# A change to a kernel

A Trainium2 kernel in raw Bass. Each change is traced through the code before it is run; then its result is given, and at the end why.

## The inputs

From the reference program:

~~~python
D_MODEL = 1024
BATCH = 1
SEQ = 256
DEPTH = 2
GRID_W = 64
CTX_LEN = 256
EPS = 1e-6
N_MOD = 9
DN_HEADS = 4
DN_HEAD_DIM = 128
DN_WIDTH = DN_HEADS * DN_HEAD_DIM
CONV_WIDTH = 3
DN_CHUNK = 64
DIFF_HEADS = 4
DIFF_QK_DIM = 64
DIFF_V_DIM = 2 * DIFF_QK_DIM
DIFF_WIDTH = DIFF_HEADS * DIFF_V_DIM
Q_BLOCK = 128
ROPE_BASE = 10000.0
RET_HEADS = 8
RET_KEY_DIM = D_MODEL // RET_HEADS
RET_VALUE_DIM = 2 * RET_KEY_DIM
RET_V_WIDTH = RET_HEADS * RET_VALUE_DIM
RET_CHUNK = 64
D_FF = 2816
N_AB_LAYERS = (DEPTH + 1) // 2
N_RET_LAYERS = DEPTH // 2
AB_SIZES = [DN_WIDTH] * 4 + [2 * DN_HEADS] * 2 + [DIFF_WIDTH] * 3
AB_IN = sum(AB_SIZES)
RET_SIZES = [RET_HEADS * RET_KEY_DIM] * 2 + [RET_V_WIDTH] * 2
RET_IN = sum(RET_SIZES)
kernel_name = "hybrid_deltanet_diffattn_retention_macaron_dit"
F32 = jnp.float32
~~~

The reference program's inputs, by name, type and shape:

~~~text
x: float32 [1, 256, 1024]
c: float32 [1, 1024]
ctx: float32 [1, 256, 1024]
c_ctx: float32 [1024]
ada_w: float32 [2, 1024, 9216]
ada_b: float32 [2, 9216]
norm_w: float32 [2, 3, 1024]
final_norm_w: float32 [1024]
ffn_w_in: float32 [2, 2, 1024, 5632]
ffn_w_out: float32 [2, 2, 2816, 1024]
ab_w_in: float32 [1, 1024, 3600]
ab_conv_w: float32 [1, 3, 1536]
dn_A_log: float32 [1, 2, 4]
dn_dt_bias: float32 [1, 2, 4]
dn_norm_w: float32 [1, 128]
diff_lambda: float32 [1, 4, 64]
diff_subln_w: float32 [1, 128]
ab_w_out: float32 [1, 1024, 1024]
ret_w_in: float32 [1, 1024, 6144]
ret_decay_logit: float32 [1, 2, 8]
ret_w_out: float32 [1, 2048, 1024]
~~~

## The kernel

This version passes the check below. Parts that the changes do not touch are left out, as marked.

~~~python
import math
import numpy as np
import concourse.bass as bass
from concourse import mybir
F32 = mybir.dt.float32
F32R = mybir.dt.float32r
BF16 = mybir.dt.bfloat16
ALU = mybir.AluOpType
ACT = mybir.ActivationFunctionType
AX = mybir.AxisListType
P = 128
D = 1024
KD = D // P
SEQ = 256
T = 2 * SEQ
# ... lines 16 to 23 left out
CTX, LAT = slice(0, SEQ), slice(SEQ, T)
NEG = -1.0e30
LEVELS = 7
C_ID, C_ONE, C_TRIF, C_TRIB, C_CUTF, C_CUTB, C_ROTD, C_ROTR = range(8)
# ... lines 28 to 70 left out
        self.sem, self.n, self.i, self.k = sem, 0, 0, 0
    def inc(self, instruction, by=1):
# ... lines 73 to 86 left out
def build(nc, a):
    sems = {}
    def sem(name):
        if name not in sems:
            sems[name] = nc.alloc_semaphore(name)
        return sems[name]
# ... lines 93 to 102 left out
    x, _ = put("x", [P, KD, T])
    h_parts, at_h = put("h_parts", [P, 2, KD, T], F32R)
    h_lo, h_hi = h_parts[:, 0], h_parts[:, 1]
    w_raw = [put(f"w_raw{i}", [P, 2048])[0] for i in range(2)]
    w_hi, w_lo = [None, None], [None, None]
    w_hi[0], at_ring = put("w_hi0", [P, 2048], F32R)
    w_lo[0], _ = put("w_lo0", [P, 2048], F32R)
    w_hi[1], _ = put("w_hi1", [P, 2048], F32R)
    w_lo[1], _ = put("w_lo1", [P, 2048], F32R)
    ada_w, at_ada = put("ada_w", [P, 2, D])
    silu_c, _ = put("silu_c", [P, 2, D])
    ada_product, _ = put("ada_product", [P, D], BF16)
    at_r = cursor[0]
    cursor[0] += 72 * 1024
    sil, at_sil = put("sil", [P, 2, T])
    prod, at_prod = put("prod", [P, 2, T])
    const, _ = put("const", [P, NCONST])
    mcol, _ = put("mcol", [P, 2, NADA])
    mbias, _ = put("mbias", [P, NADA])
    norm_g, _ = put("norm_g", [P, 7, KD])
    mod, _ = put("mod", [P, 6, 3, 2, KD])
    mod_tmp, _ = put("mod_tmp", [P, 2, KD])
    conv_w, _ = put("conv_w", [P, 12, 3])
    vecs, _ = put("vecs", [P, 8])
    gate_in, _ = put("gate_in", [P, 2, 32])
    small, _ = put("small", [P, 512])
    hid_parts, _ = put("hid_parts", [P, 2, FA, T], F32R, at=at_r)
    hid_lo, hid_hi = hid_parts[:, 0], hid_parts[:, 1]
    ada0, _ = put("ada0", [P, KD, D], at=at_r)
    c_cols = small[:, 440:440 + 2 * KD]
    KB = 1024
    dn, _ = put("dn", [P, 4, DNH, T], at=at_r)
    df, _ = put("df", [P, 3 * DFH, T], at=at_r + 32 * KB)
    df_v, _ = put("df_v", [P, NT, DFH, P], at=at_r + 56 * KB)
    df_o, _ = put("df_o", [P, NT, DFH, P], at=at_r + 64 * KB)
    k_tok, _ = put("k_tok", [P, NT, DNH, P], at=at_r + 32 * KB)
    v_tok, _ = put("v_tok", [P, NT, DNH, P], at=at_r + 40 * KB)
    dn_sq, _ = put("dn_sq", [P, 2, DNH, T], at=at_r + 48 * KB)
# ... lines 141 to 143 left out
    for c in range(2):
        s0 = spots[10 * c:10 * c + 10]
# ... lines 146 to 159 left out
    levels, _ = put("levels", [P, LEVELS * P], at=at_r + 64 * KB)
    g_sums, _ = put("g_sums", [P, 3, 32], at=at_r + 68 * KB)
    g_rest, _ = put("g_rest", [P, 2, 32], at=at_r + 68 * KB + 512)
    g_exps, _ = put("g_exps", [P, 2, 32], at=at_r + 69 * KB)
    dn_o, _ = put("dn_o", [P, NT, DNH, P], at=at_r + 16 * KB)
    y_dn, _ = put("y_dn", [P, DNH, T], at=at_r)
    o_sq, _ = put("o_sq", [P, NT * DNH, P], at=at_r + 8 * KB)
    df_sq, _ = put("df_sq", [P, NT * DFH, P], at=at_r)
    y_df, _ = put("y_df", [P, DFH, T], at=at_h + 24 * KB)
    rq, _ = put("rq", [P, RH, SEQ], at=at_r)
    rk, _ = put("rk", [P, RH, T], at=at_r + 8 * KB)
    rv, _ = put("rv", [P, NT, 2 * D], at=at_r + 24 * KB)
    rg, _ = put("rg", [P, 16, SEQ], at=at_r + 56 * KB)
    ry_span, _ = put("ry_span", [P, 4, 16, SEQ], F32R, at=at_r + 8 * KB)
    ry_parts = ry_span[:, 0:4:3]
    ry_lo, ry_hi = ry_span[:, 0], ry_span[:, 3]
    rc, _ = put("rc", [P, 12 * SEQ], at=at_ada)
# ... lines 177 to 180 left out
    r_square, _ = put("r_square", [P, 2 * SEQ], at=at_h + 28 * KB)
    ps = nc.alloc_psum_tensor("ps", [P, 8, 512], F32)
    NRM = 4
    def c_(i):
        return const[:, i * P:(i + 1) * P]
    ident, ones = c_(C_ID), c_(C_ONE)
    def over(ap, n):
        return ap.unsqueeze(1).to_broadcast([P, n, ap.shape[1]])
    def spread(ap, n):
        return ap.unsqueeze(2).to_broadcast([P, ap.shape[1], n])
    runs = []
    def run(name, n, elems, source):
        s0 = sum(r[2] for r in runs)
# ... lines 194 to 206 left out
    run("diff", 6, 2048, tiles("w_ab", 0))
# ... lines 208 to 213 left out
    run("retq", 4, 2048, tiles("w_ret", 0))
    run("retk", 4, 2048, tiles("w_ret", 4))
# ... lines 216 to 219 left out
    R = {r[0]: r for r in runs}
    STEPS = sum(r[2] for r in runs)
    ELEMS = [r[3] for r in runs for _ in range(r[2])]
    def walk(eng, name, body, tallies=(), skip=0, unrolled=False):
        _, s0, n, _, _ = R[name]
# ... lines 225 to 227 left out
        if looped >= 2:
# ... lines 229 to 236 left out
            first = skip + 2 * looped
        else:
            first = skip
# ... lines 240 to 245 left out
    step_done = sem("step_done")
    acc_free = sem("acc_free")
# ... lines 248 to 251 left out
    sq_ready = sem("sq_ready")
    sq_added = sem("sq_added")
    ssq_done = sem("ssq_done")
    root_done = sem("root_done")
    inverse_done = sem("inverse_done")
    rstd_done = sem("rstd_done")
    mod_ready = sem("mod_ready")
# ... lines 259 to 261 left out
    h_lo_done = sem("h_lo_done")
    ada_ready = [sem(f"ada_ready{i}") for i in range(2)]
    ada_dot = sem("ada_dot")
# ... lines 265 to 271 stand in the diff
        for part, nf in (("a", FA), ("b", FB)):
            ups_before[f"up{j}{part}"] = count
            count += nf
    RESIDENT = 9
    ADA_SHIFT = KD
    ADA_START = 2 * KD
    c_loaded, x_loaded = sem("c_loaded"), sem("x_loaded")
    ada0_ready, ada0_done = [sem(f"ada0_ready{k}") for k in range(KD)], sem("ada0_done")
    def sp_program(sp):
# ... lines 281 to 294 left out
        for name, s0, n, elems, source in runs:
# ... lines 296 to 300 left out
            first = 0
            if s0 == 0:
                load(0, 0, 0, wait=False)
                load(1, 1, 1, wait=False)
                first = 2
# ... lines 306 to 313 left out
        for half in range(2):
# ... lines 315 to 319 left out
    def pool_program(pool):
        def tile(t, slot, wait=True):
            if wait:
                pool.wait_ge(ada_dot, 2 * t - 2)
            index = t if isinstance(t, int) and t < ADA_SHIFT else t - ADA_START + ADA_SHIFT
# ... lines 325 to 339 left out
    def split_hi(act, s, slot, elems):
        act.wait_ge(raw_ready[slot], 8 * (s - slot) + 16)
        if not (isinstance(s, int) and s < 2):
            act.wait_ge(step_done, s - 1)
        act.activation(w_hi[slot][:, 0:elems], w_raw[slot][:, 0:elems], ACT.Copy).then_inc(hi_ready, 1)
    def act_up(act, name, cols):
        n = cols.stop - cols.start
        u0 = ups_before[name] - ups_before["up3a"]
        def body(s, slot, r, ahead):
            act.wait_ge(step_done, s + 1)
# ... lines 350 to 352 left out
            else:
                act.activation(sil[:, slot, 0:n], ps[:, 2 * slot, cols], ACT.Silu).then_inc(silu_done, 1)
            if ahead:
                split_hi(act, s + 2, slot, ahead)
            act.wait_ge(acc_free, s + 3)
            if cols == LAT:
                act.activation(sil[:, slot, 0:n], sil[:, slot, 0:n], ACT.Silu).then_inc(silu_done, 1)
# ... lines 360 to 362 left out
        walk(act, name, body, unrolled=cols == LAT)
    def act_plain(act, name):
        def body(s, slot, r, ahead):
            if ahead:
# ... lines 367 to 375 stand in the diff
            if r >= 2:
                act.wait_ge(ssq_done, r - 1)
        elif not (isinstance(r, int) and r < 2):
            act.wait_ge(sq_added, adds_before(norm) + r - 2)
        out = sil[:, 0, 0:n] if norm != "n00" and isinstance(r, int) and r == 0 else prod[:, slot, 0:n]
        act.activation(out, x[:, bass.ds(r, 1), cols].rearrange("p a n -> p (a n)"),
# ... lines 382 to 390 stand in the diff
                split_hi(act, s + 2, slot, ahead)
# ... lines 392 to 397 stand in the diff
        act.activation(norm_columns(norm, t0, 0), ps[:, NRM, t0:NT], ACT.Sqrt, bias=vecs[:, 2:3],
                       scale=scale).then_inc(root_done, 1)
    def act_modulate(act, norm):
        k, base_c = norms.index(norm), chunks_before[norm]
        def one(c, b):
            act.wait_ge(normed, base_c + c + 1)
            if not (isinstance(c, int) and base_c + c < 2):
                act.wait_ge(h_lo_done, base_c + c - 1)
            for st, cols in live(norm):
                last = act.activation(sil[:, b, cols], prod[:, b, cols], ACT.Identity,
                                      bias=mod[:, k, 1, st, bass.ds(c, 1)], scale=mod[:, k, 0, st, bass.ds(c, 1)])
            last.then_inc(shifted, 1)
            act.wait_ge(shifted, base_c + c + 1)
            cols = streams_of(norm)
            act.activation(h_hi[:, bass.ds(c, 1), cols].rearrange("p a n -> p (a n)"), sil[:, b, cols],
                           ACT.Copy).then_inc(h_hi_done, 1)
        one(0, 0)
        one(1, 1)
        with act.Fori(0, (KD - 2) // 2) as i:
            for b in range(2):
                one(2 * i + 2 + b, b)
# ... lines 419 to 421 left out
        return ((1, LAT),) if norm in ("n12", "fin") else ((0, CTX), (1, LAT))
    ALL = slice(0, T)
    def scalar_program(act):
# ... lines 425 to 434 left out
        split_hi(act, 1, 1, ELEMS[1])
        act_modulate(act, "n00")
        act_up(act, "up0a", ALL)
# ... lines 438 to 461 stand in the diff
        act_modulate(act, "n12")
        act_up(act, "up3a", LAT)
        act_plain(act, "down3a")
# ... lines 465 to 468 left out
    def split_lo(dve, s, slot, elems):
        dve.wait_ge(hi_ready, s + 1)
        dve.tensor_tensor(w_lo[slot][:, 0:elems], w_raw[slot][:, 0:elems], w_hi[slot][:, 0:elems].bitcast(F32),
                          ALU.subtract).then_inc(lo_ready, 1)
    def ada_tile(dve, t, slot):
        dve.wait_ge(ada_ready[slot], 8 * ((t if isinstance(t, int) and t < ADA_SHIFT else t - ADA_START + ADA_SHIFT) - slot) + 16)
        for st in range(2):
            if not (isinstance(t, int) and t == 0 and st == 0):
                dve.wait_ge(ada_dot, 2 * t + st)
            dve.scalar_tensor_tensor(out=ada_product[:], in0=ada_w[:, slot, :], scalar=1.0, in1=silu_c[:, st, :],
                                     op0=ALU.mult, op1=ALU.mult, accum_out=mcol[:, st, bass.ds(t, 1)]) \
               .then_inc(ada_dot, 1)
    ada_next = [0]
    def dve_up(dve, name, cols, ada):
        u0, t0 = ups_before[name], ada_next[0]
        n = cols.stop - cols.start
        def body(s, slot, r, ahead):
            if cols == LAT:
                dve.wait_ge(lat_copied, u0 - ups_before["up3a"] + r + 1)
                parts = sil[:, slot, :].rearrange("p (u t) -> p u t", u=2)
                dve.tensor_tensor(parts, ps[:, 2 * slot:2 * slot + 2, LAT], parts, ALU.add).then_inc(acc_free, 1)
# ... lines 490 to 495 left out
            else:
# ... lines 497 to 499 left out
                dve.tensor_tensor(prod[:, slot, 0:n], sil[:, slot, 0:n], ps[:, 2 * slot + 1, cols], ALU.mult) \
                   .then_inc(acc_free, 1)
# ... lines 502 to 504 left out
            dve.tensor_tensor(hid_lo[:, bass.ds(r, 1), cols].rearrange("p a n -> p (a n)"), prod[:, slot, 0:n],
                              hid_hi[:, bass.ds(r, 1), cols].rearrange("p a n -> p (a n)").bitcast(F32),
                              ALU.subtract).then_inc(hidden_lo, 1)
            for q in range(ada):
                ada_tile(dve, t0 + ada * r + q, (t0 + q) % 2)
        walk(dve, name, body, skip=2)
        ada_next[0] += ada * R[name][2]
    def dve_down(dve, name, norm_gate, streams, ada, norm=None):
# ... lines 513 to 524 stand in the diff
                if n and streams is not BOTH:
                    order_v.inc(last)
                    order_v.wait_by(dve)
                last = dve.scalar_tensor_tensor(out=xc, in0=ps[:, 2 * slot, cols],
                                                scalar=mod[:, k, 2, st, bass.ds(r, 1)], in1=xc,
                                                op0=ALU.mult, op1=ALU.add)
# ... lines 531 to 542 stand in the diff
        def bias(m):
            return over(mbias[:, t + m * KD:t + (m + 1) * KD], 2)
        dve.wait_ge(ada_dot, 2 * (t + 3 * KD)) if norm != "n00" else None
        order_v.inc(dve.tensor_tensor(mod_tmp[:], mcol[:, :, t + KD:t + 2 * KD], bias(1), ALU.add))
        order_v.wait_by(dve)
        order_v.inc(dve.scalar_tensor_tensor(out=mod[:, k, 0], in0=mod_tmp[:], scalar=1.0,
                                             in1=over(norm_g[:, k, :], 2), op0=ALU.add, op1=ALU.mult))
        dve.tensor_tensor(mod[:, k, 1], mcol[:, :, t:t + KD], bias(0), ALU.add).then_inc(mod_ready, 1)
        order_v.wait_by(dve)
    def dve_gate(dve, norm):
# ... lines 553 to 556 left out
        order_v.wait_by(dve)
        order_v.inc(dve.tensor_scalar(mod[:, k, 2], mod_tmp[:], 1.0 if k % 3 == 1 else 0.5, None, ALU.mult))
        order_v.wait_by(dve)
    def norm_columns(norm, t0, at):
# ... lines 561 to 571 stand in the diff
        def normalise(c, b):
            if not (isinstance(c, int) and base_c + c < 2):
                dve.wait_ge(shifted, base_c + c - 1)
            dve.tensor_tensor(prod[:, b, cols], flat(x, c), ps[:, NRM, cols], ALU.mult).then_inc(normed, 1)
        def lo_part(c, b):
            dve.wait_ge(h_hi_done, base_c + c + 1)
            dve.tensor_tensor(flat(h_lo, c), sil[:, b, cols], flat(h_hi, c).bitcast(F32), ALU.subtract) \
               .then_inc(h_lo_done, 1)
        normalise(0, 0)
        normalise(1, 1)
        with dve.Fori(0, (KD - 2) // 2) as i:
            for b in range(2):
                lo_part(2 * i + b, b)
                normalise(2 * i + 2 + b, b)
        lo_part(KD - 2, 0)
        lo_part(KD - 1, 1)
        dve.wait_ge(h_lo_done, base_c + KD)
    BOTH = ((0, CTX), (1, LAT))
    ONLY = ((1, LAT),)
    def vector_program(dve):
        dve.memset(vecs[:, 2:3], EPS).then_inc(sem("eps_set"), 1)
        dve.memset(vecs[:, 3:4], 0.0).then_inc(sq_added, 1)
        for slot in range(2):
            dve.memset(sil[:, slot], 0.0).then_inc(acc_free, 1)
# ... lines 596 to 607 left out
        ada_next[0] = ADA_START
        dve.wait_ge(ada_dot, 2 * ADA_START)
        dve_mod(dve, "n00")
        dve_modulate(dve, "n00")
        dve_up(dve, "up0a", ALL, 2)
# ... lines 613 to 646 stand in the diff
        dve_mod(dve, "n12")
        dve_inverse(dve, "n12", 2)
        dve_modulate(dve, "n12")
        dve_gate(dve, "n12")
        dve_up(dve, "up3a", LAT, 0)
        dve_down(dve, "down3a", "n12", ONLY, 0)
# ... lines 653 to 659 stand in the diff
            if c % (KD // 2) == KD // 2 - 1:
                last.then_inc(sem("out_ready"), 1)
    def products(pe, out, slot, off, nk, rhs_hi, rhs_lo, first=True, last=True):
        for k in range(nk):
            hi = w_hi[slot][:, off + k * P:off + (k + 1) * P]
            lo = w_lo[slot][:, off + k * P:off + (k + 1) * P]
            pe.matmul(out, lo, rhs_hi(k), start=first and k == 0, stop=False)
            pe.matmul(out, hi, rhs_lo(k), start=False, stop=False)
            mm = pe.matmul(out, hi, rhs_hi(k), start=False, stop=last and k == nk - 1)
        return mm
    def pe_ready(pe, s):
        pe.wait_ge(lo_ready, s + 1)
        pe.wait_ge(acc_free, s + 1)
    def joint_products(pe, out, slot, off, parts, start, stop):
        pe.matmul(out, w_hi[slot][:, off:off + P], parts, start=start, stop=stop, skip_group_check=True)
        return pe.matmul(out[:, LAT], w_lo[slot][:, off:off + P], parts[:, 1], start=False, stop=stop,
                         skip_group_check=True)
    def pair_products(pe, s, slot, cols, norm=None):
        pe_ready(pe, s)
        for k in range(KD if norm else 0):
            pe.wait_ge(h_lo_done, chunks_before[norm] + k + 1)
            for u in range(2):
                if cols == LAT:
                    mm = joint_products(pe, ps[:, 2 * slot + u, :], slot, u * D + k * P, h_parts[:, :, k, LAT],
                                        k == 0, k == KD - 1)
                else:
                    mm = products(pe, ps[:, 2 * slot + u, cols], slot, u * D + k * P, 1, lambda _: h_hi[:, k, cols],
                                  lambda _: h_lo[:, k, cols], k == 0, k == KD - 1)
        for u in range(0 if norm else 2):
            for k in range(KD if cols == LAT else 0):
                mm = joint_products(pe, ps[:, 2 * slot + u, :], slot, u * D + k * P, h_parts[:, :, k, LAT],
                                    k == 0, k == KD - 1)
            if cols != LAT:
                mm = products(pe, ps[:, 2 * slot + u, cols], slot, u * D, KD,
                              lambda k: h_hi[:, k, cols], lambda k: h_lo[:, k, cols])
# ... lines 695 to 700 stand in the diff
        for t in range(t0, NT):
# ... lines 702 to 710 stand in the diff
            for k in range(nk):
                if up and isinstance(r, int) and r == 0 and k == nk - 1:
                    pe.wait_ge(hidden_lo, up)
                if ready and isinstance(r, int) and r == 0:
                    ready(k)
                whi = w_hi[slot][:, k * P:(k + 1) * P]
                wlo = w_lo[slot][:, k * P:(k + 1) * P]
                if cols == LAT:
                    mm = joint_products(pe, ps[:, 2 * slot, :], slot, k * P, parts(k), k == 0, k == nk - 1)
                    continue
                lo, hi = parts(k)[:, 0], parts(k)[:, 1]
                pe.matmul(ps[:, 2 * slot, cols], wlo, hi, start=k == 0, stop=False)
                pe.matmul(ps[:, 2 * slot, cols], whi, lo, start=False, stop=False)
# ... lines 724 to 736 stand in the diff
                           start=True, stop=True)
        mm.then_inc(rstd_done, 1)
    def pe_ffn(pe, j, cols, of, norm, t0):
        for part, nf in (("a", FA), ("b", FB)):
# ... lines 741 to 744 left out
    def tensor_program(pe):
        pe.wait_ge(x_loaded, 32)
        for r in range(KD):
            pe.wait_ge(sq_ready, r + 1)
            pe_ssq(pe, "n00", r, prod[:, r % 2], 0).then_inc(ssq_done, 1)
        pe.wait_ge(c_silu, 1)
        for k in range(KD):
            pe.wait_ge(ada0_ready[k], 16)
            for n in range(KD):
                mm = pe.matmul(ps[:, 5, 2 * n:2 * n + 2], ada0[:, k, n * P:(n + 1) * P],
                               c_cols[:, 2 * k:2 * k + 2], start=k == 0 and n == 0, stop=k == KD - 1,
                               skip_group_check=True)
# ... lines 757 to 763 stand in the diff
                pe_merge(pe)
# ... lines 765 to 775 stand in the diff
        pe_rstd(pe, "n12", 2)
        pe_ffn(pe, 3, LAT, "n12", "fin", 2)
        pe_rstd(pe, "fin", 2)
# ... lines 779 to 782 left out
    gates, _ = put("gates", [P, 12, 32])
    ab_tok, G_Y, G_ABS, G_EXP, G_S, G_S2, G_POLY, G_OUT = (gates[:, n, :] for n in range(8))
    log_decay, beta, g_tmp = gates[:, 8, :], gates[:, 9, :], gates[:, 10, :]
    ab_raw, _ = put("ab_raw", [P, NT, 16])
    qk_inv = small[:, 460:492].rearrange("p (w t h) -> p w t h", w=2, t=NT)
    qk_root = small[:, 16:48].rearrange("p (w t h) -> p w t h", w=2, t=NT)
    attn_s, _ = put("attn_s", [P, 6])
    attn_n, _ = put("attn_n", [P, 2, 12])
# ... lines 791 to 828 left out
    ATTN = [(h, qt, SEQ if qt < 2 else T) for h in range(DFH) for qt in range(NT)]
    S_DIFF_END = R["conv"][1]
    DV_BANKS = (4, 5, 6, 4)
    def pe_diff(pe):
# ... lines 833 to 841 left out
        for n in range(len(ATTN) + 2):
            if n < len(ATTN):
                h, qt, nk = ATTN[n]
# ... lines 845 to 865 left out
    def pe_turn_probs(pe, n):
        nk = ATTN[n][2]
# ... lines 868 to 873 left out
    def pe_weigh_values(pe, n):
        h, qt, nk = ATTN[n]
# ... lines 876 to 882 left out
    def act_diff(act):
# ... lines 884 to 889 left out
        for n in range(len(ATTN) + 2):
            if n < len(ATTN):
                nk, st = ATTN[n][2], attn_n[:, n % 2]
# ... lines 893 to 895 left out
                for m in range(2):
                    last = act.activation(at_probs[n % 2][:, m, 0:nk], ps[:, 2 * (n % 2) + m, 0:nk], ACT.Exp,
                                          bias=st[:, 2 + m:3 + m], scale=0.125, accum_out=st[:, 4 + m:5 + m])
                last.then_inc(probs_done, 1)
            if 1 <= n <= len(ATTN):
                nk = ATTN[n - 1][2]
# ... lines 902 to 906 left out
            if n >= 2:
                h, qt, nk = ATTN[n - 2]
# ... lines 909 to 921 left out
    def dve_lambda(dve):
        lam = small[:, 64:320]
        for m in range(2):
            last = dve.tensor_tensor(sil[:, 0, m * 64:(m + 1) * 64],
# ... lines 926 to 930 left out
    def dve_diff(dve):
# ... lines 932 to 938 left out
        for n in range(len(ATTN) + 1):
            if n >= 1:
                nk, st, probs, mixed = ATTN[n - 1][2], attn_n[:, (n - 1) % 2], at_probs[(n - 1) % 2], at_mixed[(n - 1) % 2]
# ... lines 942 to 992 left out
    def dve_conv(dve):
        def body(s, slot, r, ahead):
            dve.wait_ge(conv_center, 2 * r + 2)
            for side, (dst, src, tap) in enumerate(((slice(1, SEQ), slice(0, SEQ - 1), 0), (slice(0, SEQ - 1), slice(1, SEQ), 2))):
                for u in range(2):
                    out = prod[:, u, :].rearrange("p (a t) -> p a t", a=2)[:, :, dst]
                    tap_w = conv_w[:, bass.ds(2 * r + u, 1), tap:tap + 1].rearrange("p a b -> p (a b)")
                    last = dve.scalar_tensor_tensor(
# ... lines 1001 to 1146 left out
    def first(s, b):
        return s == 0 and b == 0
# ... lines 1149 to 1155 left out
    iv_pe, iv_act, iv_dve = ([sem(f"dn_{n}{c}") for c in range(2)] for n in ("products", "scalar", "vector"))
    st_pe, st_act, st_dve = ([sem(f"dn_scan_{n}{d}") for d in range(2)] for n in ("products", "scalar", "vector"))
    g_summed, g_read, g_ready, g_grown = (sem(f"dn_g_{n}") for n in ("summed", "read", "ready", "grown"))
# ... lines 1159 to 1263 left out
        before = f"{(2 * s + b - 1) // 2}{(b + 1) % 2}"
# ... lines 1265 to 1351 left out
    def dve_invert(dve, s):
# ... lines 1353 to 1382 left out
        for l in range(1, LEVELS - 1):
            for c in range(2):
# ... lines 1385 to 1391 left out
                part = crossed(nrm[c], l)
                dve.tensor_tensor(part, part, parted(bank(1, c), l), ALU.subtract).then_inc(iv_dve[c], 1)
                inv(dve, iv_pe, INV_PE, c, s, f"T{l}")
                part = crossed(trn[c], l)
# ... lines 1396 to 1410 left out
        for c in range(2):
            inv(dve, iv_pe, INV_PE, c, s, "T6")
            part = crossed(trn[c], LEVELS - 1)
# ... lines 1414 to 1456 left out
    def act_merge(act):
# ... lines 1458 to 1461 left out
        for half in range(2):
# ... lines 1463 to 1466 left out
        act.activation(o_stat[1], o_stat[0], ACT.Sqrt, bias=vecs[:, 2:3], scale=1.0 / P).then_inc(o_rooted, 1)
# ... lines 1468 to 1472 left out
    def dve_merge(dve):
        deltanet_done(dve)
        def split(c):
            dve.wait_ge(y_hi_done, c + 1)
            dve.tensor_tensor(h_lo[:, c, :], y_chunk(c), h_hi[:, c, :].bitcast(F32), ALU.subtract).then_inc(y_lo_done, 1)
        order_v.inc(dve.tensor_tensor(o_stat[2], q_scale, q_scale, ALU.mult))
        for half in range(2):
            hh = slice(8 * half, 8 * half + 8)
            dve.wait_ge(o_squared, half + 1)
# ... lines 1482 to 1490 left out
        for half in range(2):
            hh = slice(8 * half, 8 * half + 8)
            dve.tensor_tensor(o_heads[:, hh], o_heads[:, hh], spread(o_stat[2][:, hh], P), ALU.mult).then_inc(o_scaled, 1)
# ... lines 1494 to 1504 left out
    def pe_merge(pe):
        for t in range(NT):
            pe.wait_ge(o_scaled, t // 2 + 1)
            for h in range(DNH):
                mm = pe.transpose(ps[:, 4 + t, h * P:(h + 1) * P], dn_o[:, t, h, :], ident)
# ... lines 1510 to 1516 stand in the diff
        for r in range(R["diff"][2]):
            diff_body(R["diff"][1] + r, (R["diff"][1] + r) % 2, r)
        pe_ab16(pe)
# ... lines 1520 to 1539 left out
    def dve_ab(dve):
        def body(s, slot, r, ahead):
            dve.wait_ge(step_done, s + 1)
            dve.tensor_copy(df[:, bass.ds(2 * r, 2), :], ps[:, 2 * slot:2 * slot + 2, :]).then_inc(acc_free, 1)
# ... lines 1544 to 1559 left out
    q_copied, gate_copied = sem("ret_q_copied"), sem("ret_gate_copied")
# ... lines 1561 to 1563 left out
    lg, _ = put("lg", [P, 32])
    rs, _ = put("rs", [P, 2, 6])
    r_staged, r_exps, r_decayed = sem("ret_staged"), sem("ret_exps"), sem("ret_decayed")
    r_scores, r_weighed, r_mixed = sem("ret_scores"), sem("ret_weighed"), sem("ret_mixed")
    r_squared, r_rooted, r_inverse, r_scaled = (sem(f"ret_{n}") for n in ("squared", "rooted", "inverse", "scaled"))
    r_turned, r_gated, r_hi, r_lo = (sem(f"ret_{n}") for n in ("turned", "gated", "hi", "lo"))
# ... lines 1570 to 1585 left out
    def pool_retention(pool):
# ... lines 1587 to 1589 left out
        pool.wait_ge(step_done, S_RG + 8)
# ... lines 1591 to 1595 left out
    def pe_rotate(pe, s, slot, r):
        pe.wait_ge(acc_free, s + 3)
        pe.matmul(ps[:, 5 + slot, :], c_(C_ROTR), sil[:, slot, :], start=True, stop=True).then_inc(rrot, 1)
    def pe_ret(pe):
# ... lines 1600 to 1610 stand in the diff
            pe.wait_ge(acc_free, s + 3)
            if not (isinstance(r, int) and r == 0):
                pe.wait_ge(v_placed, r)
            else:
# ... lines 1615 to 1622 left out
        pe.wait_ge(acc_free, S_RG + 8 + 2)
        def body(h, b, has):
# ... lines 1625 to 1643 left out
            if has(-1):
                pe.wait_ge(r_scaled, h)
                for f in range(2):
                    for qt in range(2):
                        mm = pe.transpose(ps[:, 7 - b, f * 256 + qt * P:f * 256 + (qt + 1) * P],
                                          prod[:, 1 - b, qt * 256 + f * P:qt * 256 + (f + 1) * P], ident)
                mm.then_inc(r_turned, 1)
        head_slots(pe, body)
    def act_ret(act):
        def q_body(s, slot, r, ahead):
            act.wait_ge(step_done, s + 1)
            if r >= 2:
                act.wait_ge(rroped, r - 1)
            act.activation(sil2[slot], ps[:, 2 * slot:2 * slot + 2, CTX], ACT.Copy).then_inc(q_copied, 1)
            split_hi(act, s + 2, slot, ahead)
        walk(act, "retq", q_body)
        act_plain(act, "retk")
        act_softplus(act, 16, 2)
# ... lines 1662 to 1672 left out
        def g_body(s, slot, r, ahead):
            act.wait_ge(step_done, s + 1)
# ... lines 1675 to 1678 left out
            act.wait_ge(acc_free, s + 3)
# ... lines 1680 to 1684 left out
        def body(h, b, has):
            if has(1):
# ... lines 1687 to 1691 left out
                act.activation(back[:, 512:1024], rc[:, 0:512], ACT.Exp, scale=lb).then_inc(r_exps, 1)
                act.activation(dec[:, 0:512], rc[:, 1536:2048], ACT.Exp, scale=lf)
                act.activation(back[:, 0:512], rc[:, 2048:2560], ACT.Exp, scale=lb).then_inc(r_exps, 1)
# ... lines 1695 to 1711 left out
    def dve_ret(dve):
# ... lines 1713 to 1723 left out
        for name, out, total in (("retq", q_out, 0), ("retk", k_out, 4)):
            s0, n = R[name][1], R[name][2]
# ... lines 1726 to 1866 left out
~~~

## The check

Each version is built for the chip and then run in the instruction-level simulator with its race detector on. The run must end, and the outputs must be finite and agree with the reference within bounds. A version can fail by a data race, a semaphore race, a deadlock, NaN or inf, wrong values, a read of memory that it has not written, or a refusal by the build. The simulator fills memory that was never written with NaN and refuses most reads of bytes that still belong to an earlier tile.

## Change 1, to the kernel above

~~~diff
--- before.py
+++ after.py
@@ -265,7 +265,24 @@
     loaded = sem("loaded")
     c_silu = sem("c_silu")
     norms = ["n00", "n01", "n02", "n10", "n11", "n12", "fin"]
-    chunks_before = {n: KD * i for i, n in enumerate(norms)}
+    TAIL = KD - 2
+    SEAMS = {"n01": (CTX, LAT), "n02": (CTX, LAT), "n10": (CTX, LAT), "n11": (LAT, CTX)}
+    whole = [n for n in norms if n not in SEAMS]
+    chunks_before = {n: KD * i for i, n in enumerate(whole)}
+    seam_before = {n: i for i, n in enumerate(SEAMS)}
+    squares_before, count = {}, 0
+    for n in norms:
+        squares_before[n] = count
+        count += TAIL if n in SEAMS else KD
+    seam_made, seam_placed, seam_squared = sem("seam_made"), sem("seam_placed"), sem("seam_squared")
+    seam_summed, seam_rooted, seam_inverse, seam_spread = (sem(f"seam_{n}") for n in ("summed", "rooted", "inverse", "spread"))
+    seam_scaled, seam_hi, seam_lo = sem("seam_scaled"), sem("seam_hi"), sem("seam_lo")
+    def seam_count(norm, half, per):
+        return (2 * seam_before[norm] + half) * per
+    def stream(cols):
+        return 0 if cols == CTX else 1
+    def token_tiles(cols):
+        return range(cols.start // P, cols.stop // P)
     ups_before = {}
     count = 0
     for j in range(4):
@@ -367,9 +384,9 @@
                 split_hi(act, s + 2, slot, ahead)
         walk(act, name, body)
     def adds_before(norm):
-        return 1 + (KD - 2) * (norms.index(norm) - 1)
+        return 1 + sum(TAIL - 1 if n in SEAMS else KD - 2 for n in norms[1:norms.index(norm)])
     def sums_before(norm):
-        return 0 if norm == "n00" else KD + norms.index(norm) - 1
+        return 0 if norm == "n00" else KD + whole.index(norm) - 1
     def act_square(act, norm, r, slot, cols):
         n = cols.stop - cols.start
         if norm == "n00":
@@ -382,9 +399,14 @@
                        ACT.Square).then_inc(sq_ready, 1)
     warm_root, _ = put("warm_root", [P, 1])
     warmed = sem("warmed")
+    SEAM = (NRM, NRM + 1)
     def act_down_norm(act, name, norm, cols):
         s0 = R[name][1]
         def body(s, slot, r, ahead):
+            if norm in SEAMS and isinstance(r, int) and r >= TAIL:
+                if r == TAIL:
+                    act_seam(act, norm, s0 + TAIL)
+                return
             if isinstance(r, int) and r == KD - 1:
                 act.activation(warm_root[:], vecs[:, 2:3], ACT.Sqrt).then_inc(warmed, 1)
             if ahead:
@@ -392,6 +414,46 @@
             act.wait_ge(acc_free, s + 3)
             act_square(act, norm, r, slot, cols)
         walk(act, name, body, skip=2)
+    def scaled_part(c, cols):
+        return (prod[:, 0, cols], prod[:, 1, cols], sil[:, 1, cols], sil[:, 0, cols])[c % 4]
+    def act_seam(act, norm, s6):
+        k = norms.index(norm)
+        done = seam_count(norm, 0, 1)
+        def square(half, i):
+            cols = SEAMS[norm][half]
+            if half == 0:
+                act.wait_ge(seam_placed, done + i + 1)
+            else:
+                act.wait_ge(acc_free, s6 + i + 3)
+            act.activation(prod[:, (s6 + i) % 2, cols], x[:, TAIL + i, cols], ACT.Square).then_inc(seam_squared, 1)
+        def root(half):
+            t = token_tiles(SEAMS[norm][half])
+            act.wait_ge(seam_summed, done + half + 1)
+            act.activation(norm_columns(norm, 0, 0)[:, t.start:t.stop], ps[:, SEAM[half], t.start:t.stop], ACT.Sqrt,
+                           bias=vecs[:, 2:3], scale=1.0 / D).then_inc(seam_rooted, 1)
+        def shift(half, c):
+            cols = SEAMS[norm][half]
+            act.wait_ge(seam_scaled, seam_count(norm, half, KD) + c + 1)
+            act.activation(h_hi[:, c, cols], scaled_part(c, cols), ACT.Identity,
+                           bias=mod[:, k, 1, stream(cols), c:c + 1]).then_inc(seam_hi, 1)
+        act.activation(warm_root[:], vecs[:, 2:3], ACT.Sqrt).then_inc(warmed, 1)
+        for i in range(2):
+            act.wait_ge(sq_added, adds_before(norm) + TAIL - 2 + i)
+            square(0, i)
+        root(0)
+        split_hi(act, s6 + 2, s6 % 2, ELEMS[s6 + 2])
+        for c in range(4):
+            shift(0, c)
+        square(1, 0)
+        shift(0, 4)
+        shift(0, 5)
+        square(1, 1)
+        shift(0, 6)
+        shift(0, 7)
+        split_hi(act, s6 + 3, (s6 + 1) % 2, ELEMS[s6 + 3])
+        root(1)
+        for c in range(KD):
+            shift(1, c)
     def act_root(act, norm, t0, scale):
         k = norms.index(norm)
         act.wait_ge(ssq_done, sums_before(norm) + (KD if norm == "n00" else 1))
@@ -438,24 +500,16 @@
         act_plain(act, "down0a")
         act_up(act, "up0b", ALL)
         act_down_norm(act, "down0b", "n01", ALL)
-        act_root(act, "n01", 0, 1.0 / D)
-        act_modulate(act, "n01")
         act_ab(act)
         act_down_norm(act, "about", "n02", ALL)
-        act_root(act, "n02", 0, 1.0 / D)
-        act_modulate(act, "n02")
         act_up(act, "up1a", ALL)
         act_plain(act, "down1a")
         act_up(act, "up1b", ALL)
         act_down_norm(act, "down1b", "n10", ALL)
-        act_root(act, "n10", 0, 1.0 / D)
-        act_modulate(act, "n10")
         act_up(act, "up2a", ALL)
         act_plain(act, "down2a")
         act_up(act, "up2b", ALL)
         act_down_norm(act, "down2b", "n11", ALL)
-        act_root(act, "n11", 0, 1.0 / D)
-        act_modulate(act, "n11")
         act_ret(act)
         act_down_norm(act, "retout", "n12", LAT)
         act_root(act, "n12", 2, 1.0 / D)
@@ -513,12 +567,17 @@
         k, t0 = norms.index(norm_gate), ada_next[0]
         total = streams[-1][1].stop - streams[0][1].start
         def body(s, slot, r, ahead):
-            if norm and not (isinstance(r, int) and r < 2):
-                dve.wait_ge(sq_ready, chunks_before[norm] + r)
+            if norm and not (isinstance(r, int) and (r < 2 or norm in SEAMS and r > TAIL)):
+                dve.wait_ge(sq_ready, squares_before[norm] + r)
                 dve.wait_ge(sq_added, adds_before(norm) + r - 2)
                 dve.tensor_tensor(sil[:, 0, 0:total], sil[:, 0, 0:total], prod[:, 1 - slot, 0:total], ALU.add) \
                    .then_inc(sq_added, 1)
-            dve.wait_ge(step_done, s + 1)
+            if not (norm in SEAMS and isinstance(r, int) and r >= TAIL):
+                dve.wait_ge(step_done, s + 1)
+            if norm in SEAMS and isinstance(r, int) and r >= TAIL:
+                if r == TAIL:
+                    dve_seam(dve, norm, k, s)
+                return
             parts = streams if streams is BOTH else ((1, CTX), (1, LAT))
             for n, (st, cols) in enumerate(parts):
                 xc = x[:, bass.ds(r, 1), cols if streams is BOTH else LAT].rearrange("p a n -> p (a n)")
@@ -531,12 +590,76 @@
             last.then_inc(acc_free, 1)
             if ahead:
                 split_lo(dve, s + 2, slot, ahead)
-            if ada and not (ada == 2 and isinstance(r, int) and r == KD - 1):
+            if ada:
                 ada_tile(dve, t0 + r, (t0 + slot + R[name][1]) % 2)
         walk(dve, name, body, skip=2 if norm else 0, tallies=() if streams is BOTH else ((order_v, 2),))
         ada_next[0] += R[name][2] if ada else 0
-    def dve_left_tile(dve):
-        ada_tile(dve, ada_next[0] - 1, (ada_next[0] - 1) % 2)
+    def dve_left_tiles(dve):
+        for t in (ada_next[0] - 2, ada_next[0] - 1):
+            ada_tile(dve, t, t % 2)
+    def dve_seam(dve, norm, gate, s6):
+        k = norms.index(norm)
+        done = seam_count(norm, 0, 1)
+        def place(half, i):
+            cols = SEAMS[norm][half]
+            xc = x[:, TAIL + i, cols]
+            op = dve.scalar_tensor_tensor(out=xc, in0=ps[:, 2 * ((s6 + i) % 2) + half, cols],
+                                          scalar=mod[:, gate, 2, stream(cols), TAIL + i:TAIL + i + 1], in1=xc,
+                                          op0=ALU.mult, op1=ALU.add)
+            op.then_inc(acc_free if half else seam_placed, 1)
+        def inverse(half):
+            t = token_tiles(SEAMS[norm][half])
+            dve.wait_ge(seam_rooted, done + half + 1)
+            dve.reciprocal(norm_columns(norm, 0, 8)[:, t.start:t.stop], norm_columns(norm, 0, 0)[:, t.start:t.stop]) \
+               .then_inc(seam_inverse, 1)
+        def scale(half, c):
+            cols = SEAMS[norm][half]
+            if c == 0:
+                dve.wait_ge(seam_spread, done + half + 1)
+                if half == 0:
+                    dve.wait_ge(seam_placed, done + 2)
+                else:
+                    dve.wait_ge(acc_free, s6 + 4)
+            if c >= 4:
+                dve.wait_ge(seam_lo, seam_count(norm, half, KD) + c - 3)
+            dve.scalar_tensor_tensor(out=scaled_part(c, cols), in0=x[:, c, cols],
+                                     scalar=mod[:, k, 0, stream(cols), c:c + 1], in1=ps[:, SEAM[half], cols],
+                                     op0=ALU.mult, op1=ALU.mult).then_inc(seam_scaled, 1)
+        def low(half, c):
+            cols = SEAMS[norm][half]
+            dve.wait_ge(seam_hi, seam_count(norm, half, KD) + c + 1)
+            dve.scalar_tensor_tensor(out=h_lo[:, c, cols], in0=scaled_part(c, cols),
+                                     scalar=mod[:, k, 1, stream(cols), c:c + 1], in1=h_hi[:, c, cols].bitcast(F32),
+                                     op0=ALU.add, op1=ALU.subtract).then_inc(seam_lo, 1)
+        for i in range(2):
+            dve.wait_ge(seam_made, seam_count(norm, 0, 1) + i + 1)
+            place(0, i)
+        dve.wait_ge(mod_ready, k + 1)
+        inverse(0)
+        scale(0, 0)
+        scale(0, 1)
+        dve.wait_ge(step_done, s6 + 1)
+        place(1, 0)
+        scale(0, 2)
+        scale(0, 3)
+        split_lo(dve, s6 + 2, s6 % 2, ELEMS[s6 + 2])
+        for c in range(4):
+            low(0, c)
+            scale(0, c + 4)
+            if c == 0:
+                dve.wait_ge(step_done, s6 + 2)
+                place(1, 1)
+        for c in range(4, KD):
+            low(0, c)
+        split_lo(dve, s6 + 3, (s6 + 1) % 2, ELEMS[s6 + 3])
+        inverse(1)
+        for c in range(4):
+            scale(1, c)
+        for c in range(4):
+            low(1, c)
+            scale(1, c + 4)
+        for c in range(4, KD):
+            low(1, c)
     def dve_mod(dve, norm):
         k = norms.index(norm)
         t = 3 * KD * k
@@ -561,11 +684,11 @@
         first = 320 + 16 * norms.index(norm) + at
         return small[:, first + t0:first + NT]
     def dve_inverse(dve, norm, t0):
-        dve.wait_ge(root_done, norms.index(norm) + 1)
+        dve.wait_ge(root_done, whole.index(norm) + 1)
         dve.reciprocal(norm_columns(norm, t0, 8), norm_columns(norm, t0, 0)).then_inc(inverse_done, 1)
     def dve_modulate(dve, norm):
         base_c, cols = chunks_before[norm], streams_of(norm)
-        dve.wait_ge(rstd_done, norms.index(norm) + 1)
+        dve.wait_ge(rstd_done, whole.index(norm) + 1)
         dve.wait_ge(mod_ready, norms.index(norm) + 1)
         def flat(ap, c):
             return ap[:, bass.ds(c, 1), cols].rearrange("p a n -> p (a n)")
@@ -613,34 +736,26 @@
         dve_gate(dve, "n00")
         dve_down(dve, "down0a", "n00", BOTH, 1)
         dve_up(dve, "up0b", ALL, 2)
+        dve_mod(dve, "n01")
         dve_down(dve, "down0b", "n00", BOTH, 2, norm="n01")
-        dve_mod(dve, "n01")
-        dve_inverse(dve, "n01", 0)
-        dve_modulate(dve, "n01")
-        dve_left_tile(dve)
+        dve_left_tiles(dve)
         dve_ab(dve)
         dve_gate(dve, "n01")
+        dve_mod(dve, "n02")
         dve_down(dve, "about", "n01", BOTH, 0, norm="n02")
-        dve_mod(dve, "n02")
-        dve_inverse(dve, "n02", 0)
-        dve_modulate(dve, "n02")
         dve_gate(dve, "n02")
         dve_up(dve, "up1a", ALL, 2)
         dve_down(dve, "down1a", "n02", BOTH, 1)
         dve_up(dve, "up1b", ALL, 2)
+        dve_mod(dve, "n10")
         dve_down(dve, "down1b", "n02", BOTH, 2, norm="n10")
-        dve_mod(dve, "n10")
-        dve_inverse(dve, "n10", 0)
-        dve_modulate(dve, "n10")
-        dve_left_tile(dve)
+        dve_left_tiles(dve)
         dve_gate(dve, "n10")
         dve_up(dve, "up2a", ALL, 0)
         dve_down(dve, "down2a", "n10", BOTH, 1)
         dve_up(dve, "up2b", ALL, 0)
+        dve_mod(dve, "n11")
         dve_down(dve, "down2b", "n10", BOTH, 0, norm="n11")
-        dve_mod(dve, "n11")
-        dve_inverse(dve, "n11", 0)
-        dve_modulate(dve, "n11")
         dve_ret(dve)
         dve_gate(dve, "n11")
         dve_down(dve, "retout", "n11", ONLY, 0, norm="n12")
@@ -653,7 +768,7 @@
         dve_up(dve, "up3b", LAT, 0)
         dve_down(dve, "down3b", "n12", ONLY, 0, norm="fin")
         dve_inverse(dve, "fin", 2)
-        dve.wait_ge(rstd_done, len(norms))
+        dve.wait_ge(rstd_done, len(whole))
         for c in range(KD):
             last = dve.scalar_tensor_tensor(out=x[:, c, LAT], in0=x[:, c, LAT], scalar=norm_g[:, 6, c:c + 1],
                                             in1=ps[:, NRM, LAT], op0=ALU.mult, op1=ALU.mult)
@@ -695,6 +810,10 @@
         mm.then_inc(step_done, 1)
     def pe_pairs(pe, name, cols, norm=None):
         def body(s, slot, r, ahead):
+            if norm in SEAMS and isinstance(r, int) and r < 2:
+                if r == 0:
+                    pe_seam_pairs(pe, name, norm, s - 2)
+                return
             pair_products(pe, s, slot, cols, norm if isinstance(r, int) and r == 0 else None)
         walk(pe, name, body, skip=2)
     def pe_ssq(pe, norm, r, squares, t0):
@@ -702,9 +821,79 @@
             mm = pe.matmul(ps[:, NRM, t:t + 1], squares[:, (t - t0) * P:(t - t0 + 1) * P], ones[:, 0:1],
                            start=r == 0 and t == t0, stop=r == KD - 1, skip_group_check=True)
         return mm
+    def pe_seam_sum(pe, norm, half, s6, part):
+        cols, bank = SEAMS[norm][half], SEAM[half]
+        if part == 0:
+            pe.wait_ge(sq_added, adds_before(norm) + TAIL - 1)
+        pe.wait_ge(seam_squared, 4 * seam_before[norm] + 2 * half + part + 1)
+        operands = (sil[:, 0], prod[:, s6 % 2]) if part == 0 else (prod[:, (s6 + 1) % 2],)
+        for n, squares in enumerate(operands):
+            for t in token_tiles(cols):
+                mm = pe.matmul(ps[:, bank, t:t + 1], squares[:, t * P:(t + 1) * P], ones[:, 0:1],
+                               start=part == 0 and n == 0 and t == cols.start // P, stop=part == 1, skip_group_check=True)
+        if part == 1:
+            mm.then_inc(seam_summed, 1)
+    def pe_seam_spread(pe, norm, half):
+        cols, inverse = SEAMS[norm][half], norm_columns(norm, 0, 8)
+        pe.wait_ge(seam_inverse, seam_count(norm, half, 1) + 1)
+        for t in token_tiles(cols):
+            mm = pe.matmul(ps[:, SEAM[half], t * P:(t + 1) * P], inverse[:, t:t + 1].to_broadcast([P, P]), ident,
+                           start=True, stop=True)
+        mm.then_inc(seam_spread, 1)
+    def pe_seam_pairs(pe, name, norm, s6):
+        s0 = R[name][1]
+        for half, cols in enumerate(SEAMS[norm]):
+            for r in range(2):
+                slot = (s0 + r) % 2
+                if half == 0:
+                    pe_ready(pe, s0 + r)
+                for k in range(KD):
+                    if r == 0:
+                        pe.wait_ge(seam_lo, seam_count(norm, half, KD) + k + 1)
+                    for u in range(2):
+                        mm = products(pe, ps[:, 2 * slot + u, cols], slot, u * D + k * P, 1, lambda _: h_hi[:, k, cols],
+                                      lambda _: h_lo[:, k, cols], k == 0, k == KD - 1)
+                    if half == 0:
+                        pe_seam_second(pe, norm, s6, KD * r + k)
+                if half == 1:
+                    mm.then_inc(step_done, 1)
+    def pe_seam_second(pe, norm, s6, n):
+        if n == 0:
+            pe_seam_sum(pe, norm, 1, s6, 0)
+        elif n == 2:
+            pe_seam_sum(pe, norm, 1, s6, 1)
+        elif n == KD - 1:
+            pe_seam_spread(pe, norm, 1)
     def pe_down(pe, name, nk, parts, cols, norm=None, up=None, t0=0, ready=None):
         s0 = R[name][1]
+        def half_chunk(i, half, between=lambda k: None):
+            slot, cols = (s0 + TAIL + i) % 2, SEAMS[norm][half]
+            for k in range(nk):
+                lo, hi = (parts(k)[:, n, cols] for n in range(2))
+                whi = w_hi[slot][:, k * P:(k + 1) * P]
+                wlo = w_lo[slot][:, k * P:(k + 1) * P]
+                pe.matmul(ps[:, 2 * slot + half, cols], wlo, hi, start=k == 0, stop=False)
+                pe.matmul(ps[:, 2 * slot + half, cols], whi, lo, start=False, stop=False)
+                mm = pe.matmul(ps[:, 2 * slot + half, cols], whi, hi, start=False, stop=k == nk - 1)
+                between(k)
+            return mm
+        def tail(pe):
+            s6 = s0 + TAIL
+            for i in range(2):
+                pe_ready(pe, s6 + i)
+                half_chunk(i, 0).then_inc(seam_made, 1)
+            pe_seam_sum(pe, norm, 0, s6, 0)
+            def first(k):
+                if k == 3:
+                    pe_seam_sum(pe, norm, 0, s6, 1)
+            half_chunk(0, 1, first).then_inc(step_done, 1)
+            pe_seam_spread(pe, norm, 0)
+            half_chunk(1, 1).then_inc(step_done, 1)
         def body(s, slot, r, ahead):
+            if norm in SEAMS and isinstance(r, int) and r >= TAIL:
+                if r == TAIL:
+                    tail(pe)
+                return
             pe_ready(pe, s)
             if up and isinstance(r, int) and r == 0:
                 pe.wait_ge(hidden_lo, up - 1)
@@ -724,13 +913,13 @@
                 mm = pe.matmul(ps[:, 2 * slot, cols], whi, hi, start=False, stop=k == nk - 1)
             mm.then_inc(step_done, 1)
         walk(pe, name, body, skip=2)
-        if norm:
+        if norm and norm not in SEAMS:
             pe.wait_ge(sq_added, adds_before(norm) + KD - 2)
             pe_ssq(pe, norm, 0, sil[:, 0], t0)
-            pe.wait_ge(sq_ready, chunks_before[norm] + KD)
+            pe.wait_ge(sq_ready, squares_before[norm] + KD)
             pe_ssq(pe, norm, KD - 1, prod[:, (s0 + KD - 1) % 2], t0).then_inc(ssq_done, 1)
     def pe_rstd(pe, norm, t0):
-        pe.wait_ge(inverse_done, norms.index(norm) + 1)
+        pe.wait_ge(inverse_done, whole.index(norm) + 1)
         inverse = norm_columns(norm, 0, 8)
         for t in range(t0, NT):
             mm = pe.matmul(ps[:, NRM, t * P:(t + 1) * P], inverse[:, t:t + 1].to_broadcast([P, P]), ident,
@@ -757,7 +946,6 @@
         mm.then_inc(ada0_done, 1)
         pe_rstd(pe, "n00", 0)
         pe_ffn(pe, 0, ALL, "n00", "n01", 0)
-        pe_rstd(pe, "n01", 0)
         pe_ab(pe)
         def about_ready(k):
             if k == DFH:
@@ -765,11 +953,8 @@
             pe.wait_ge(y_lo_done, k + 1)
         pe_down(pe, "about", KD, lambda k: h_parts[:, :, k, :], ALL, norm="n02",
                 ready=about_ready)
-        pe_rstd(pe, "n02", 0)
         pe_ffn(pe, 1, ALL, "n02", "n10", 0)
-        pe_rstd(pe, "n10", 0)
         pe_ffn(pe, 2, ALL, "n10", "n11", 0)
-        pe_rstd(pe, "n11", 0)
         pe_ret(pe)
         pe_down(pe, "retout", 16, lambda k: ry_parts[:, :, k, :], LAT, norm="n12", t0=2,
                 ready=lambda k: pe.wait_ge(r_lo, k // 2 + 1))
@@ -1510,7 +1695,10 @@
             mm.then_inc(o_turned, 1)
     def pe_ab(pe):
         def diff_body(s, slot, r):
-            pair_products(pe, s, slot, ALL, "n01" if r == 0 else None)
+            if r == 0:
+                pe_seam_pairs(pe, "diff", "n01", s - 2)
+            if r >= 2:
+                pair_products(pe, s, slot, ALL)
             if r >= 4:
                 pe_rotate_diff(pe, 2 * r - 8)
                 pe_rotate_diff(pe, 2 * r - 7)
@@ -1600,11 +1788,26 @@
         def lagged(name, cols, follow):
             s0, n = R[name][1], R[name][2]
             def body(s, slot, r, ahead):
-                pair_products(pe, s, slot, cols, "n11" if name == "retq" and isinstance(r, int) and r == 0 else None)
+                if name == "retq" and isinstance(r, int) and r < 2:
+                    seam_queries(s, slot, r)
+                else:
+                    if name == "retk" and isinstance(r, int) and r == 0:
+                        pe.wait_ge(seam_lo, seam_count("n11", 2, KD))
+                    pair_products(pe, s, slot, cols)
                 if not (isinstance(r, int) and r == 0):
                     follow(s - 1, 1 - slot, r - 1)
             walk(pe, name, body, skip=2)
             follow(s0 + n - 1, (s0 + n - 1) % 2, n - 1)
+        def seam_queries(s, slot, r):
+            pe_ready(pe, s)
+            for k in range(KD):
+                if r == 0:
+                    pe.wait_ge(seam_lo, seam_count("n11", 0, KD) + k + 1)
+                for u in range(2):
+                    mm = joint_products(pe, ps[:, 2 * slot + u, :], slot, u * D + k * P, h_parts[:, :, k, LAT],
+                                        k == 0, k == KD - 1)
+                pe_seam_second(pe, "n11", R["retq"][1] - 2, KD * r + k)
+            mm.then_inc(step_done, 1)
         lagged("retq", LAT, lambda s, slot, r: pe_rotate(pe, s, slot, r))
         lagged("retk", ALL, lambda s, slot, r: pe_rotate(pe, s, slot, r))
         def turn_v(s, slot, r):
~~~

### Trace

1. Hunks in order.
- Constants: TAIL = 6, `SEAMS`, `whole` = n00, n12, fin; new counters; ten `seam_*` semaphores.
- `adds_before`, `sums_before`: recounted.
- `act_down_norm`, `act_seam`: ACT part of the tail; touches prod, sil, x, h_hi and banks 4 and 5.
- `scalar_program`: drops four root/modulate pairs.
- `dve_down`, `dve_left_tiles`, `dve_seam`: DVE tail; x, prod, sil, h_lo, acc_free, seam_placed.
- `dve_inverse`, `dve_modulate`, fin: indexed by `whole`.
- `vector_program`: `dve_mod` moves before each down; two left tiles.
- `pe_pairs`, `pe_seam_*`, `pe_down`: half-width chunks in banks 2*slot+half, sums and spreads in banks 4 and 5.
- `tensor_program`: four `pe_rstd` removed.
- `pe_ab`, `pe_ret`: first two steps split; `seam_queries` and a wait before retk.

2. Square counters. A seam norm issues squares r = 0..5, so `sq_ready` grows by 6, matching `count += TAIL`. DVE adds at r = 2..6, five adds, matching `TAIL - 1`. For n01 `adds_before` is 1 and for n12 it is 1+5*4 = 21. At r = 6 the add waits for `squares_before + 6` and folds the square of r = 5. `square(0, 0)` waits for base+4, the add that read chunk 4's buffer, prod[s6%2]; `square(0, 1)` waits for base+5. Both reuses of prod are ordered. Because `r == KD - 1` was already tested as an int under `first = skip + 2 * looped`, with n = 8 and skip = 2, the unrolled end begins at an even r no greater than 6, so 6 and 7 are ints.

3. Whole-norm counters. `root_done`, `inverse_done` and `rstd_done` now rise three times, and `whole.index(norm) + 1` gives 1, 2, 3. `sums_before` gives 8 for n12 and 9 for fin; the waits are 9 and 10. `chunks_before` gives 0, 8, 16. Consistent.

4. Does moving `dve_mod` earlier starve it of ada tiles? Tiles start at 16. In FFN 0 and 1 the code gives 2 per up step and 1 per down step; `about`, `up2a`, `up2b` and `down2b` give none, and `down2a` gives 1 per step. If the up steps total D_FF/128 = 22, 68 tiles are done before down0b, while n01 waits for tile 48. n02 needs 72 and has 76 after `dve_left_tiles`; n10 needs 96 and has 128; n11 needs 120 and has 144. The left tiles are `ada_next - 2` and `- 1`, the tiles of r = 6 and 7, with slot t%2 as in the loop. Closed.

5. Deadlock in an ordinary seam? PE: `half_chunk(0, 0)`, `half_chunk(1, 0)`, the sum, `half_chunk(0, 1)` with part 1 at k = 3, then the spread, which waits for `inverse(0)`. ACT squares after `seam_placed`, then runs `root(0)`. DVE places both chunks, inverts, then scales after the spread. `split_hi(s6+2)` waits for `step_done` s6+1, made before the spread. `place(1, 1)` waits for s6+2, after `half_chunk(1, 1)`, which needs nothing more from DVE. In the pairs, n = 2 needs `square(1, 1)`: ACT reaches it after shift(0, 5), whose scale follows `low(0, 1)`. n = 7 needs `inverse(1)`, which DVE reaches without PE. No cycle.

6. PSUM. The accumulation groups of halves 0 and 1 sit in banks 2*slot and 2*slot+1 during the tail. In the pairs, half 1's `start` clears the bits of a bank whose half 0 is already complete; the Trainium skill's PSUM page says the flag clears bits and not data, so half 0's values stand. In the sums only the first tile has `start`; the neighbouring column then overwrites because its bit is clear. Bank 4 is spread only after the root has read it. `pe_ready(s6+2)` waits for acc_free s6+3, which is `place(1, 0)`. Collisions are closed for these.

7. h columns under `about`, whose operands are h_parts. `shift(0, c)` writes h_hi in half 0's columns after the spread, which follows both `half_chunk(i, 0)`. Half 1 is shifted only after the second spread, behind `half_chunk(1, 1)` in PE's order. Closed.

8. sil and prod within the seam. `scaled_part` uses prod0, prod1, sil1, sil0 for c%4. Reuse at c+4 waits for `seam_lo` c+1, and each `low` follows its `seam_hi`, so ACT and DVE have both finished. The half 1 squares and the sum of sil[:, 0] use the other columns, and `scale(1, 0)` follows the second spread. Inside the seam the buffers are safe.

9. After the seam: who next writes sil? For up1a, up2a and diff, PE's first `step_done` comes at the end of half 1 with r = 0, after waiting for `seam_lo` of every k. Silu's `act.wait_ge(step_done, s + 1)` therefore follows every `low(1, c)`. Closed for those three.

10. n11 is different: does retq's first step cover half 1? `seam_queries` at r = 0 waits only for `seam_count("n11", 0, KD) + k + 1`, which is half 0. It also waits, through `pe_seam_second`, for the half 1 squares and `inverse(1)`. Then `mm.then_inc(step_done, 1)`. Nothing in it waits for a half 1 `seam_lo`; that wait, `seam_count("n11", 2, KD)` = 64, stands only before retk.

11. ACT after n11's seam: its last instruction is `shift(1, 7)`, which waits for the last `seam_scaled`. Next comes `act_ret`, whose first walk is retq. `q_body` at r = 0 does `act.wait_ge(step_done, s + 1)`, skips `rroped` because r < 2, and issues `act.activation(sil2[slot], ps[:, 2 * slot:2 * slot + 2, CTX], ACT.Copy)`. No line stands between. The definition of sil2 is left out, but `pe_rotate` reads the result as `sil[:, slot, :]`, and the copy's 2*256 elements fill a whole sil row, the CTX columns included.

12. DVE at that time: `scale(1, 7)` is followed by `low(1, 4)` to `low(1, 7)`. `low(1, 6)` reads `sil[:, 1, CTX]` and `low(1, 7)` reads `sil[:, 0, CTX]` as in0. `low(1, 7)` cannot start before `shift(1, 7)` increments `seam_hi`, and that is the ACT instruction directly before `q_body`. Retq's `step_done` needs only the spread at n = 7 and a last pair of products, while DVE still has eight scales and eight lows to run. So the copy is free to start as `low(1, 7)` becomes ready.

13. Is there another order? `q_copied` and `rroped` lead onwards from the copy and not back to DVE's `low`. `split_hi` follows the copy in r = 0. The retk wait is PE's and comes later. Over r = 0 and 1 both slots of sil are written, so whichever parity retq begins with, sil0 is overwritten with no edge from `low(1, 7)`. ACT and DVE are separate queues, ordered only by semaphores. The suspicion holds: a write by ACT against a read by DVE.

14. Remaining place: `pe_rotate` for retq writes bank 5 or 6 while half 1 scales read bank 5. It waits for acc_free s+3. `q_body` does not increment `acc_free`, so the count must come from DVE's later work in `dve_ret`, behind all scales; the printed DVE lines stop before it, so this is left there. New operands are legal: one PSUM input per DVE instruction, and no GpSimd access.

15. Forecast: the counters, banks and ordinary seams hold, and no deadlock or refusal is seen. The first fault met is at n11: retq's copy into sil is not ordered after `low(1, 6)` and `low(1, 7)`. The missing edge does not depend on the schedule, so the race detector should report it. Wrong h_lo in the CTX columns would be only its consequence.

Verdict before the run: it fails with a data race (chance of passing: 7 in 100).

### Result

The version failed with a data race.

~~~text
RaceCondition: Single-core race (core 0)
WRITE(sil_60) without proper synchronization with prior op READ(sil_60) which is DVE instruction #1222, but this WRITE is only synchronized with DVE instructions through #1219.
Prior Instruction I-6795 : DVE TensorScalarPtr wait:S[seam_hi]>=63 out=[dt.float32r@h_parts_50_set+3072:[[8192, 128], [1, 256]]] in=[dt.float32@sil_60_set+512:[[1024, 128], [1, 256]], dt.float32@mod_66_set+214:[[288, 128], [1, 1]], dt.float32@h_parts_50_set+7168:[[8192, 128], [1, 256]]] op0=AluOpType.add reverse0=False op1=AluOpType.subtract reverse1=False apply_transpose=False is_tensor_scalar_addr=False is_scalar_tensor_tensor=True is_tensor_tensor_scan=False negate_second_output=False  update:S[seam_lo]++1
Current Instruction I-2625 : ACT Activation wait:S[step_done]>=138 out=[dt.float32@sil_60_set+512:[[1024, 128], [1, 512]]] in=[dt.float32@ps_set+1024:[[4096, 128], [512, 2], [1, 256]], 0, 1, 0] func=ActivationFunctionType.Copy  update:S[ret_q_copied]++1
  F
~~~

## Trying a fix

Steps 10 to 13 found it. DVE #1222, `seam_hi`>=63, is `low(1, 6)` reading `sil[:, 1, CTX]`; ACT's copy I-2625, `step_done`>=138, overwrites that row, ordered only through #1219. ACT needs `seam_lo` 64 before its retq walk, covering `low(1, 7)` and sil0 too.

~~~diff
--- before.py
+++ after.py
@@ -1860,4 +1860,5 @@
             act.activation(sil2[slot], ps[:, 2 * slot:2 * slot + 2, CTX], ACT.Copy).then_inc(q_copied, 1)
             split_hi(act, s + 2, slot, ahead)
+        act.wait_ge(seam_lo, seam_count("n11", 2, KD))
         walk(act, "retq", q_body)
         act_plain(act, "retk")
~~~

The count is (2*3+2)*8 = 64, reached by `low(1, 7)`, so both sil rows are free before the first copy. No cycle appears: DVE's last scales need PE's spread in the first retq step and shifts that ACT has already issued, and neither needs the copy. The remaining risk is a second fault hidden behind this one, such as banks 5 and 6 or the left-out retention code, which the stopped run may not have reached. Chance of passing: 85 in 100.

The patched version passed the check.

The run confirms that the wait removes the reported race and adds no deadlock; the patched version was not run on a chip. It is a cure: ACT's copy now follows the reads it would overwrite. It gives up the overlap of the last lows with retq's first copy and with the `split_hi` behind it in ACT's queue; PE's early retq products stay. The first copy writes slot 1 and by itself needs only count 63, for `low(1, 6)`; the second writes slot 0 and needs 64. The wait sits before the walk, so it covers either starting slot. No other printed place needs the same mend.

## Why change 1 failed

The deciding rule is the Trainium skill's overview: engines run in parallel and only semaphores order them. A semaphore raised by PE carries DVE's progress only as far as PE itself waited. Before the change, `pair_products` with "n11" waited for every chunk's `h_lo_done` before the first retq `step_done`, so that count also gave leave to overwrite sil. A chip could overwrite what `low` reads and spoil `h_lo` (not run).

The trace in hindsight. The forecast was right, and steps 10 to 13 decided it by the right pair. Step 12's "needs only the spread at n = 7" is false: `mm` is the last product at k = 7, issued before `pe_seam_second` reaches n = 7, so this `step_done` does not depend on the spread. Step 10's "and `inverse(1)`. Then `mm.then_inc(step_done, 1)`" has the same fault: that wait comes after the `mm` matmul on PE. The first `step_done` needs half 0's lows and, through the n = 0 and n = 2 sums, the half 1 squares. Step 5's "which DVE reaches without PE" is false too: `inverse(1)` waits for `root(1)`, and that waits for the `seam_summed` of PE's n = 2 sum; the sum comes earlier in PE's order than n = 7, so there is still no cycle. Step 9 names Silu's wait for diff as well, but the printed Silu lines belong to the up walks; what ACT does first under diff is left out, so that case rests on the patched run. Step 11 rested on the left-out `sil2`; the message confirms sil offset 512 with 512 elements. The message names only `low(1, 6)`; the slot 0 pair with `low(1, 7)` is likely. Step 14's bank 5 doubt rested on left-out lines; the patched version met no objection there.

To carry over. When a change splits a step so that its completion semaphore no longer waits for all earlier producers, check every other engine that used that semaphore as permission to overwrite a shared buffer, counting which reads its remaining waits cover.
